# Two-layer conditioned trunk: state-space and forget-gated attention mixing, then gated FFN

A Trainium2 kernel in Tile, and a series of changes to it. Each change is traced through the code, then its result is given.

The kernel runs two layers over 512 tokens of width 1024, with activations kept as high and low F32R parts and each `gemm` step made of three products. `jobs` lists the GEMM work; `W` adds up PE time in microseconds and, at each `W.poll()`, steps side generators such as `ssm_quarter`, `ssm_ahead` and `ada_later`, which yield the delay until their next step. `tc.manual_schedule` keeps PE instructions in the order in which the code writes them, while semaphores order the engines around each tile. The state-space part runs in four quarters per layer: `sp` matmuls, a vector scan, `yp` matmuls, then `ztp` transposes. Layer 1's constants are computed during layer 0's FFN, stored in DRAM and reloaded, and all these work tiles share the 11 slots of tag `quad`.

## The inputs

The reference program's inputs, by name, type and shape:

~~~text
x: float32 [1, 512, 1024]
c: float32 [1, 1024]
w_ada: float32 [2, 1024, 6144]
b_ada: float32 [2, 6144]
g_pre_mix: float32 [2, 1024]
g_post_mix: float32 [2, 1024]
g_pre_ffn: float32 [2, 1024]
g_post_ffn: float32 [2, 1024]
w_in: float32 [2, 1024, 4104]
lam_re: float32 [2, 32, 64]
lam_im: float32 [2, 32, 64]
log_dt: float32 [2, 32]
b_re: float32 [2, 32, 64, 16]
b_im: float32 [2, 32, 64, 16]
c_re: float32 [2, 32, 16, 64]
c_im: float32 [2, 32, 16, 64]
d_skip: float32 [2, 512]
w_glu: float32 [2, 512, 512]
b_glu: float32 [2, 512]
b_f: float32 [2, 8]
w_pa: float32 [2, 512, 1024]
w_pb: float32 [2, 512, 1024]
w_o: float32 [2, 1024, 1024]
w_ffn_gate: float32 [2, 1024, 2816]
w_ffn_up: float32 [2, 1024, 2816]
w_ffn_down: float32 [2, 2816, 1024]
~~~

## The kernel

This version passes the check below. Parts that the changes do not touch are left out, as marked.

~~~python
import contextlib
import numpy as np
import concourse.bacc as bacc
import concourse.bass as bass
import concourse.tile as tile
from concourse import mybir
from concourse.bass_utils import run_bass_kernel_spmd
from concourse.masks import make_identity
F32 = mybir.dt.float32
F32R = mybir.dt.float32r
BF16 = mybir.dt.bfloat16
I32 = mybir.dt.int32
AF = mybir.ActivationFunctionType
ALU = mybir.AluOpType
PSUM = bass.MemoryType.PSUM
L, S, D, FF = 2, 512, 1024, 2816
KT = D // 128
FT = FF // 128
H = 8
NP = 16
ROUND = 12582912.0
VB_ADA, VG1, VG2, VG3, VG4, VBG, VBF, VD = 0, 48, 56, 64, 72, 80, 84, 85
NV = 89
class Weave:
    def __init__(self, tc):
        self.tc = tc
        self.t = 0.0
        self.side = []
    def add(self, gen, delay=0.0, lift=0):
        self.side.append([self.t + delay, gen, lift])
    def step(self, e):
        try:
            with self.tc.high_priority(offset=e[2]) if e[2] else contextlib.nullcontext():
                e[0] = self.t + next(e[1])
        except StopIteration:
            self.side.remove(e)
    def poll(self):
        for e in list(self.side):
            if e[0] <= self.t:
                self.step(e)
    def wait(self, cond):
        while not cond():
            e = min(self.side, key=lambda e: e[0])
            self.t = max(self.t, e[0])
            self.step(e)
# ... lines 46 to 58 left out
def trunk(tc, a, out, dbg=None):
    nc = tc.nc
    v, g, sc, te = nc.vector, nc.gpsimd, nc.scalar, nc.tensor
    W = Weave(tc)
    def mm(o, lhsT, rhs, **kw):
        te.matmul(o, lhsT, rhs, **kw)
        n = rhs.free_size()
        if any(kw.get("tile_position", (0, 0))):
            W.t += 0.025
        else:
            W.t += n / 2400 * (1 if rhs.dtype != F32 else 2 if kw.get("is_transpose") else 4)
    with contextlib.ExitStack() as ctx:
        ctx.enter_context(tc.manual_schedule(engines={mybir.EngineType.PE}))
        cp = ctx.enter_context(tc.tile_pool(name="cp", bufs=1))
        wp = ctx.enter_context(tc.tile_pool(name="wp", bufs=2))
        bp = ctx.enter_context(tc.tile_pool(name="bp", bufs=1))
        qp = ctx.enter_context(tc.tile_pool(name="qp", bufs=11))
        tp = ctx.enter_context(tc.tile_pool(name="tp", bufs=4))
        sp = ctx.enter_context(tc.tile_pool(name="sp", bufs=4))
        pg = ctx.enter_context(tc.tile_pool(name="pg", bufs=4, space=PSUM))
        ps = ctx.enter_context(tc.tile_pool(name="ps", bufs=2, space=PSUM))
        def slot(i, dt=F32, name="b", shape=(128, 4, 512)):
            return bp.tile(list(shape), dt, tag=f"slot{i}", name=name)
        def quad(shape=(128, 2, 512), dt=F32, name="p"):
            return qp.tile(list(shape), dt, tag="quad", name=name)
        def tmp(shape=(128, 512), dt=F32, name="t"):
            return tp.tile(list(shape), dt, tag="tmp", name=name)
        def ch(name="c"):
            return tp.tile([128, 2, 256], F32, tag="ch", name=name, bufs=4)
        def half(name="f"):
            return tp.tile([128, 256], F32, tag="half", name=name, bufs=3)
        def gps(name="gp"):
            return pg.tile([128, 512], F32, tag="g", name=name)
        def mps(name="mp"):
            return ps.tile([128, 512], F32, tag="m", name=name)
        def aps(name="ap"):
            return ps.tile([128, 512], F32, tag="s", name=name)
        xT = cp.tile([128, KT, S], F32, name="xT")
        vec = cp.tile([128, L, NV], F32, name="vec")
        lam = cp.tile([128, 3, L * NP], F32, name="lam")
        cc = cp.tile([128, KT], F32, name="cc")
# ... lines 100 to 104 left out
        ident = cp.tile([128, 128], F32, name="ident")
        make_identity(nc, ident)
        ones = cp.tile([128, 32], F32, name="ones")
        g.memset(ones, 1.0)
        eye4 = cp.tile([128, 128], F32, name="eye4")
# ... lines 110 to 112 left out
        cond = cp.tile([128, KT], F32, name="cond")
        sc.activation(cond, cc, AF.Silu)
        mod = cp.tile([128, L, 48], F32, name="mod")
        modg = cp.tile([128, L, 4, 8], F32, name="modg")
        hbg = cp.tile([128, L, 4], F32, name="hbg")
        v.tensor_scalar(hbg, vec[:, :, VBG:VBG + 4], 0.5, None, ALU.mult)
        have = set()
        def derive(l, m, c0, c1):
            sl = mod[:, l, 8 * m + c0:8 * m + c1]
            def gv(at):
                return vec[:, l, at + c0:at + c1]
            if m == 1:
# ... lines 125 to 151 left out
        def ada_later(ns, pace):
            for n in ns:
                l, m = divmod(n, 6)
                for hf in range(2):
                    acc = sp.tile([128, 512], F32, tag="acc", name="acc", bufs=1)
                    for q in range(4):
                        w = wp.tile([128, 1024], F32, tag="wraw", name="aw", bufs=3)
                        nc.sync.dma_start(w, a["w_ada"][n - 2, hf, q])
                        for i in range(2):
                            kt = 2 * q + i
                            wk = w[:, 512 * i:512 * i + 512]
                            if kt == 0:
                                v.tensor_scalar(acc, wk, cond[:, 0:1], None, ALU.mult)
                            else:
                                v.scalar_tensor_tensor(acc, wk, cond[:, kt:kt + 1], acc, ALU.mult, ALU.add)
                        yield pace if q < 3 else pace + 2.0
                    p = aps("adap")
                    av = acc.rearrange("p (m j i) -> p m j i", m=4, j=4)
                    for j in range(4):
                        mm(p[32 * j:32 * j + 32, 0:128], ones, av[:, :, j, :], start=True, stop=True,
                           tile_position=(0, 32 * j))
                    tr = tmp([128, 128], name="adat")
                    v.transpose(tr, p[:, 0:128])
                    c0, c1 = 4 * hf, 4 * hf + 4
                    v.tensor_tensor(mod[:, l, 8 * m + c0:8 * m + c1],
                                    tr.rearrange("p (m r) -> p m r", r=32)[:, :, 0],
                                    vec[:, l, 8 * m + c0:8 * m + c1], ALU.add)
                    derive(l, m, c0, c1)
        def unit(src, n=1024, at=None, lo_eng=None, pin=False):
            raw = wp.tile([128, 1024], F32, tag="wraw", name="wraw", bufs=3)
            nc.sync.dma_start(raw[:, 0:n], src)
            if at is None:
                w = wp.tile([128, 2, 1024], F32R, tag="wpair", name="wpair", bufs=3)
# ... lines 185 to 192 left out
        def at_quads():
            return quad([128, 1024], F32R, "khi"), quad([128, 1024], F32R, "klo")
        def at_slot(i):
            t = slot(i, F32R, "kept", (128, 2, 1024))
            return t[:, 0], t[:, 1]
        ALL = slice(0, 512)
        HALF = (slice(0, 256), slice(256, 512))
        def gemm(p, w, xs, kts, off=0, first=True, last=True, cs=ALL):
            hi, lo = w
            n = len(kts)
            for i, kt in enumerate(kts):
                c = off + 128 * i
                xh, xl = (x[:, cs] for x in xs(kt))
                mm(p[:, cs], hi[:, c:c + 128], xh, start=(first and i == 0), stop=False)
                mm(p[:, cs], hi[:, c:c + 128], xl, start=False, stop=False)
                mm(p[:, cs], lo[:, c:c + 128], xh, start=False, stop=(last and i == n - 1))
                if cs is ALL or i % 2:
                    W.poll()
        def split_x(hi, lo, src):
            sc.copy(hi, src)
            v.tensor_tensor(lo, src, hi.bitcast(F32), ALU.subtract)
        def kpair(ts):
            return lambda kt: (ts[0][kt // 4][:, kt % 4], ts[1][kt // 4][:, kt % 4])
        H_PRIO = [300, 200, 100, 0]
        X_ENG = "vvgg"
        def rms_sums(sqs, n):
# ... lines 219 to 225 left out
            m, y, t1, t2 = (sp.tile([128, nt], F32, tag=x, name=x, bufs=2) for x in ("nm", "ny", "nt", "nu"))
            yi = sp.tile([128, nt], I32, tag="nyi", name="nyi", bufs=2)
# ... lines 228 to 240 left out
        def rms_rows(yf, n):
            y, f = yf
            q = mps("rbp")
            for t in range(n // 128):
                mm(q[:, 128 * t:128 * t + 128], y[:, t:t + 1].to_broadcast([128, 128]), ident,
                   is_transpose=True, start=True, stop=True)
            return q, f
        def rms_bcast(rows, n):
            rb = half("rb") if n == 256 else tmp(name="rb")
            sc.mul(rb, rows[0][:, 0:n], rows[1])
            return rb
        def add_sq(acc, src, k, e=None):
            n = src.shape[-1]
            if k == 0:
                sc.activation(acc, src, AF.Square)
            else:
                t = half("sqt") if n == 256 else tmp(name="sqt")
                sc.activation(t, src, AF.Square)
                (e or g).tensor_tensor(acc, acc, t, ALU.add)
        def new_h(r):
            t = [slot(i, F32R, "h") for i in r]
            return [t[0], t[2]], [t[1], t[3]]
# ... lines 263 to 288 left out
            def __init__(self, r):
                self.r, self.hs, self.made = r, None, [0, 0]
            def ready(self, hf, j=4):
                W.wait(lambda: self.made[hf] >= j)
# ... lines 293 to 348 left out
        def small(name):
            return cp.tile([128, L * NP], F32, name=name)
        bank = []
        def sm():
            t, n = bank
            bank[1] = n + 1
            return t[n % 64 // 32][:, n % 32]
        def TT(x, y, op):
            o = sm()
            v.tensor_tensor(o, x, y, op)
            return o
        def TS(x, s1, op0, s2=None, op1=None):
            o = sm()
            if op1 is None:
                v.tensor_scalar(o, x, s1, None, op0)
            else:
                v.tensor_scalar(o, x, s1, s2, op0, op1)
            return o
        def STT(x, s, y, op0, op1):
            o = sm()
            v.scalar_tensor_tensor(o, x, s, y, op0, op1)
            return o
        def rnd(x, scale):
            k = TS(x, scale, ALU.mult)
            k = TS(k, ROUND, ALU.add)
            return TS(k, ROUND, ALU.subtract)
# ... lines 375 to 388 left out
        def cmul(xr, xi, yr, yi):
            re = TT(TT(xr, yr, ALU.mult), TT(xi, yi, ALU.mult), ALU.subtract)
            im = TT(TT(xr, yi, ALU.mult), TT(xi, yr, ALU.mult), ALU.add)
            return re, im
        def unitize(xr, xi):
            n = TT(TT(xr, xr, ALU.mult), TT(xi, xi, ALU.mult), ALU.add)
            f = TS(n, -0.5, ALU.mult, 1.5, ALU.add)
            return TT(xr, f, ALU.mult), TT(xi, f, ALU.mult)
        rho4 = small("rho4")
        f0 = [small("f0r"), small("f0i")]
        lpw = [cp.tile([128, L * NP, 3], F32, name=f"lpw{i}") for i in range(2)]
        lpn = [cp.tile([128, L * NP, 3], F32, name=f"lpn{i}") for i in range(2)]
        lpd = [cp.tile([128, L * NP, 4], F32, name=f"lpd{i}") for i in range(2)]
        head = cp.tile([128, 2, L * NP, 8], F32, name="head")
        phs = [[small(f"ph{k}{i}") for i in range(2)] for k in range(4)]
        def ssm_small():
            bank[:] = [[quad([128, 32, L * NP], name="bank") for _ in range(2)], 0]
            held = quad([128, 32, L * NP], name="held")
            lre = held[:, 0]
            v.tensor_scalar(lre, lam[:, 0], -1e-4, None, ALU.min)
# ... lines 409 to 428 left out
            v.tensor_copy(e, expf(ar))
            yield
            p = TS(z, 1.0 / 362880, ALU.mult)
            for c in (-1.0 / 5040, 1.0 / 120, -1.0 / 6):
# ... lines 433 to 441 left out
            v.tensor_copy(c1[1], ci)
            yield
            lp = [[lpd[i][:, :, 3 - k] for i in range(2)] for k in range(4)]
            for i in range(2):
# ... lines 446 to 450 left out
            for k in range(3):
                for i in range(2):
                    v.tensor_copy(lpw[i][:, :, k], lp[k][i])
                    v.tensor_scalar(lpn[i][:, :, k], lp[k][i], -1.0, None, ALU.mult)
            yield
            n = TT(TT(lre, lre, ALU.mult), TT(lam[:, 1], lam[:, 1], ALU.mult), ALU.add)
            inv = sm()
# ... lines 458 to 464 left out
            e2 = TT(e, e, ALU.mult)
            v.tensor_tensor(rho4, e2, e2, ALU.mult)
            cr, ci = unitize(*cmul(c1[0], c1[1], c1[0], c1[1]))
            v.memset(head[:, 0, :, 0], 1.0)
            v.memset(head[:, 1, :, 0], 0.0)
            for k in range(7):
                cr, ci = unitize(*cmul(cr, ci, cr, ci))
                if k < 3:
                    rotate(v, head, [cr, ci], 1 << k, L * NP)
                else:
                    v.tensor_copy(phs[k - 3][0], cr)
                    v.tensor_copy(phs[k - 3][1], ci)
        def rotate(e, tab, ph, n, npr):
            sh = [128, 2, npr, n]
            pb = [x.unsqueeze(1).unsqueeze(3).to_broadcast(sh) for x in ph]
            xy = quad([128, 2, 2, npr, n], name="rt")
            x, y = xy[:, 0], xy[:, 1]
            src = tab[:, :, :, 0:n]
            e.tensor_tensor(x, src, pb[0], ALU.mult)
            e.tensor_tensor(y, src, pb[1], ALU.mult)
            e.tensor_tensor(tab[:, 0, :, n:2 * n], x[:, 0], y[:, 1], ALU.subtract)
            e.tensor_tensor(tab[:, 1, :, n:2 * n], x[:, 1], y[:, 0], ALU.add)
        def ssm_consts(l, q):
            ps4 = slice(NP * l + 4 * q, NP * l + 4 * q + 4)
            C = quad([128, 1024], name="C")
            bc = C[:, 0:256].rearrange("p (k a b) -> p k a b", k=4, a=4)
            b0 = C[:, 256:512].rearrange("p (k a g b) -> p k a g b", k=2, a=4, g=2)
            cxy = C[:, 512:768].rearrange("p (i k a b) -> p i k a b", i=2, k=2, a=4)
            cf = C[:, 768:896].rearrange("p (k a b) -> p k a b", k=2, a=4)
            nc.sync.dma_start(bc, a["bc"][:, l, q])
            def halves(tile, k0, k1):
                for h in range(2):
                    yield slice(64 * h, 64 * h + 64), tile[64 * h:64 * h + 64, :, k0:k1, h, :]
            def pmul(e, w, pw, pn, n, re, im, k0):
                sh = [128, 4, n, 16]
                wb = [w[:, i].unsqueeze(2).to_broadcast(sh) for i in range(2)]
                pb = [x[:, ps4].unsqueeze(3).to_broadcast(sh) for x in pw]
                qb = [x[:, ps4].unsqueeze(3).to_broadcast(sh) for x in pn]
                xy = quad([128, 4, 4, n, 16], name="pm")
                e.tensor_tensor(xy[:, 0], wb[0], pb[0], ALU.mult)
                e.tensor_tensor(xy[:, 1], wb[1], pb[1], ALU.mult)
                e.tensor_tensor(xy[:, 2], wb[0], qb[1], ALU.mult)
                e.tensor_tensor(xy[:, 3], wb[1], qb[0], ALU.mult)
                for pr, o in halves(re, k0, k0 + n):
                    e.tensor_tensor(o, xy[pr, 0], xy[pr, 1], ALU.subtract)
                for pr, o in halves(im, k0, k0 + n):
                    e.tensor_tensor(o, xy[pr, 2], xy[pr, 3], ALU.add)
            B = quad([128, 2, 4, 4, 2, 16], name="B")
            g.memset(B, 0.0)
            pmul(g, bc[:, 0:2], lpd, lpd, 4, B[:, 0], B[:, 1], 0)
            v.memset(b0, 0.0)
            for h in range(2):
                pr = slice(64 * h, 64 * h + 64)
                v.tensor_copy(b0[pr, :, :, h, :], bc[pr, 0:2])
            f = [f0[i][:, ps4].unsqueeze(1).unsqueeze(3).to_broadcast([128, 2, 4, 16]) for i in range(2)]
            v.tensor_tensor(cxy[:, 0], bc[:, 2:4], f[0], ALU.mult)
            v.tensor_tensor(cxy[:, 1], bc[:, 2:4], f[1], ALU.mult)
            v.tensor_tensor(cf[:, 0], cxy[:, 0, 0], cxy[:, 1, 1], ALU.subtract)
            v.tensor_tensor(cf[:, 1], cxy[:, 0, 1], cxy[:, 1, 0], ALU.add)
            G = quad([128, 2, 4, 4, 2, 16], name="G")
            g.memset(G, 0.0)
            pmul(v, cf, lpw, lpn, 3, G[:, 0], G[:, 1], 1)
            for h in range(2):
                pr = slice(64 * h, 64 * h + 64)
                v.tensor_copy(G[pr, 0, :, 0, h, :], cf[pr, 0])
                v.tensor_scalar(G[pr, 1, :, 0, h, :], cf[pr, 1], -1.0, None, ALU.mult)
            T = quad([128, 2, 4, 128], name="T")
            g.tensor_copy(T[:, :, :, 0:8], head[:, :, ps4])
            for k in range(4):
                rotate(g, T, [phs[k][i][:, ps4] for i in range(2)], 8 << k, 4)
            yield WAIT["b"][l]
            blt = quad([128, 2, 4, 128], name="blt")
            for i in range(2):
                p = mps("bltp")
                for j in range(4):
                    mm(p[:, 128 * j:128 * j + 128], B[:, i, j].rearrange("p a b c -> p (a b c)"),
                       ident, is_transpose=True, start=True, stop=True)
                sc.copy(blt[:, i].rearrange("p a b -> p (a b)"), p)
            yield WAIT["g"][l]
            M = quad([128, 2, 4, 128], name="M")
            g.memset(M[:, 0], 0.0)
            p = mps("mtp")
            for im in range(2):
                for j in range(4):
                    mm(p[32 * j:32 * j + 32, 0:128], b0[:, im, j].rearrange("p b c -> p (b c)"),
                       G[:, im, j].rearrange("p a b c -> p (a b c)"), start=(im == 0), stop=(im == 1),
                       tile_position=(0, 32 * j))
            row = tmp([128, 128], name="row")
            v.scalar_tensor_tensor(row, eye4, vec[:, l, VD + q:VD + q + 1], p[:, 0:128], ALU.mult, ALU.add)
            for r in range(4):
                for j in range(4):
                    sc.copy(M[32 * r:32 * r + 32, 0, j, 32 * r:128], row[32 * j:32 * j + 32, 0:128 - 32 * r])
            sc.copy(M[:, 1], rho4[:, ps4].unsqueeze(2).to_broadcast([128, 4, 128]))
            g.memset(M[:, 1, :, 0:1], 0.0)
            return (blt, G, T, M), (B.rearrange("p i a b c d -> p i (a b c d)"), C.rearrange("p (i a) -> p i a", i=2))
        saved = []
        def ssm_ahead(l):
            for q in range(4):
                kept, _ = yield from ssm_consts(l, q)
                at = tc.dram_tile([4, 128, 1024], F32, name=f"ssm{q}")
                for i, t in enumerate(kept):
                    g.dma_start(at[i], t.rearrange("p a b c d e -> p (a b c d e)" if i == 1 else "p a b c -> p (a b c)"))
                saved.append(at)
                yield WAIT["a"]
        def ssm_load(q):
            t = [quad([128, 2, 4, 4, 2, 16] if i == 1 else [128, 2, 4, 128], name=n)
                 for i, n in enumerate(("blt", "G", "T", "M"))]
            for i in (0, 2, 3, 1):
                nc.sync.dma_start(t[i].rearrange("p a b c d e -> p (a b c d e)" if i == 1 else "p a b c -> p (a b c)"),
                                  saved[q][i])
            spare = quad(name="w"), quad(name="rx")
            for x in spare:
                g.memset(x[:, 0, 0:1], 0.0)
            return t, spare
        def ssm_quarter(l, q, st):
            if l == 0:
                (blt, G, T, M), spare = yield from ssm_consts(l, q)
            else:
                (blt, G, T, M), spare = st.pop("ssm", None) or ssm_load(q)
            while "U" not in st:
                yield 0.5
            U = st["U"]
            S_ = []
            for i in range(2):
                p = aps("sp")
                for j in range(4):
                    mm(p[:, 128 * j:128 * j + 128], blt[:, i, j], U[:, 4 * q + j], start=True, stop=True)
                S_.append(p)
            tq = [T[:, i].rearrange("p a b -> p (a b)") for i in range(2)]
            w, x = spare
            v.tensor_tensor(w[:, 0], S_[0], tq[0], ALU.mult)
            v.tensor_tensor(x[:, 1], S_[0], tq[1], ALU.mult)
            v.tensor_tensor(x[:, 0], S_[1], tq[1], ALU.mult)
            v.tensor_tensor(w[:, 1], S_[1], tq[0], ALU.mult)
            v.tensor_tensor(w[:, 0], w[:, 0], x[:, 0], ALU.add)
            v.tensor_tensor(w[:, 1], w[:, 1], x[:, 1], ALU.subtract)
            rho = M[:, 1].rearrange("p a b -> p (a b)")
            for i in range(2):
                v.tensor_tensor_scan(w[:, i], rho, w[:, i], 0.0, ALU.mult, ALU.add)
            if l and q < 3:
                st["ssm"] = ssm_load(q + 1)
            X, x = blt, x.rearrange("p i (a b) -> p i a b", a=4)
            g.memset(X[:, :, :, 0:1], 0.0)
            sv = [w[:, i].rearrange("p (a b) -> p a b", a=4)[:, :, 0:127] for i in range(2)]
            tv = [T[:, i, :, 0:127] for i in range(2)]
            Xs, xs = [X[:, i, :, 1:128] for i in range(2)], [x[:, i, :, 0:127] for i in range(2)]
            v.tensor_tensor(Xs[0], sv[0], tv[0], ALU.mult)
            v.tensor_tensor(xs[0], sv[1], tv[1], ALU.mult)
            v.tensor_tensor(Xs[0], Xs[0], xs[0], ALU.subtract)
            v.tensor_tensor(Xs[1], sv[0], tv[1], ALU.mult)
            v.tensor_tensor(xs[1], sv[1], tv[0], ALU.mult)
            v.tensor_tensor(Xs[1], Xs[1], xs[1], ALU.add)
            if q < 3:
                W.add(ssm_quarter(l, q + 1, st), 9.0 if l else 0.0)
            yield WAIT["x"][l]
            p = mps("yp")
            for j in range(4):
                o = p[:, 128 * j:128 * j + 128]
                mm(o, U[:, 4 * q + j], M[:, 0, j], start=True, stop=False)
                for i in range(2):
                    mm(o, X[:, i, j], G[:, i, j].rearrange("p a b c -> p (a b c)"), start=False, stop=(i == 1))
            zn = M[:, 1].rearrange("p j (a b) -> p j a b", a=4)
            sc.activation(zn.rearrange("p j a b -> p a j b"),
                          p.rearrange("p (a j b) -> p a j b", a=4, j=4), AF.Gelu_apprx_tanh)
            yield WAIT["z"][l]
            p = mps("ztp")
            for j in range(4):
                mm(p[:, 128 * j:128 * j + 128], M[:, 1, j], ident, is_transpose=True, start=True, stop=True)
            z = st["z"]
            sc.copy(z[:, q].rearrange("p (c j) -> p j c", j=4), p.rearrange("p (j c) -> p j c", j=4))
            st["nz"] = q + 1
            if (l, q) == (0, 3):
                W.add(ada_later([2, 3, 4], 4.0))
        def u_chunks(st, un, u_slot):
            U = slot(u_slot, name="U", shape=(128, NP, 128))
            for q in range(4):
                p = mps("utp")
                for j in range(4):
                    mm(p[:, 128 * j:128 * j + 128], un[:, 4 * q + j].rearrange("p a b -> p (a b)"),
                       ident, is_transpose=True, start=True, stop=True)
                sc.copy(U[:, 4 * q:4 * q + 4].rearrange("p a b -> p (a b)"), p)
                if q < 3:
                    yield 1.2
            yield 1.5
            st["U"] = U
        jobs = []
        def job(cost, n, prep, body):
            jobs.append((cost, (n, n) if isinstance(n, int) else n, prep, body))
        def tok_part(p, w, hx, q, lhs_cols, ks=(0, 1)):
            for kk in ks:
# ... lines 655 to 665 left out
            def body(q, w):
                if q == 0:
                    box.extend(gps("tokp") for _ in range(4))
                tok_part(box, w, st["hx"], q, lhs_cols)
                if q == 3:
                    evac(box)
            for q in range(4):
                job(5.2, 1, lambda q=q: unit(src[q]), lambda w, q=q: body(q, w))
        def chunk_cols(x, j):
            return x.rearrange("p (c j) -> p j c", j=4)[:, j]
        def u_done(st, R, p):
            un = slot(R[7], name="un", shape=(128, NP, 4, 32))
            for j in range(4):
                sc.copy(un[:, :, j], p[j].rearrange("p (a b) -> p a b", b=32))
            W.add(u_chunks(st, un, R[8]), 1.0)
        def qk_evac(st, m, p, cs):
            if m < 4:
                sc.activation(st["q"][:, m, cs], p[:, cs], AF.Copy, scale=-0.125)
            else:
                sc.copy(st["k"][:, m - 4, cs], p[:, cs])
        def qk_src(l, m):
            return a["w_q"][l, m] if m < 4 else a["w_k"][l, m - 4]
        def start_ssm(l, R, st):
            st["z"] = slot(R[9], name="z")
            st["nz"] = 0
            W.add(ssm_quarter(l, 0, st), SSMD if l == 0 else 0.0)
        def forget(l, st, fw):
            p = gps("fp")
            for kt in range(KT):
                xh, xl = st["hx"](kt)
                mm(p, fw[:, kt], xh, start=(kt == 0), stop=False)
                mm(p, fw[:, kt], xl, start=False, stop=(kt == KT - 1))
            fa, fb, fc = (tmp([8, 512], name=n) for n in ("fa", "fb", "fc"))
            sc.activation(fb, p[32:40, :], AF.Identity, bias=vec[32:40, l, VBF:VBF + 1])
            v.tensor_tensor(fa, p[0:8, :], fb, ALU.add)
# ... lines 701 to 704 left out
            v.tensor_tensor(fa, fa, fb, ALU.subtract)
            v.tensor_tensor_scan(fc, ones[0:8, 0:1].to_broadcast([8, 512]), fa, 0.0, ALU.mult, ALU.add)
            st["cum"] = tc.dram_tile([8, 512], F32, name=f"cumd{l}")
            nc.sync.dma_start(st["cum"], fc)
        def f_weights(l):
            fraw = sp.tile([128, KT, 8], F32, tag="fraw", name="fraw", bufs=1)
            nc.sync.dma_start(fraw, a["w_f"][l])
            fw = wp.tile([128, KT, 128], F32R, tag="wraw", name="fw", bufs=3)
            g.memset(fw.bitcast(F32), 0.0)
            sc.copy(fw[:, :, 0:8], fraw)
            v.tensor_tensor(fw[:, :, 32:40], fraw, fw[:, :, 0:8].bitcast(F32), ALU.subtract)
            return fw
        def attention(l, st):
# ... lines 718 to 720 left out
            def decay(hp):
                cb = cbs[hp] = [tmp(name="cb") for _ in range(2)]
                for e in range(2):
                    nc.sync.dma_start(cb[e], st["cum"][2 * hp + e:2 * hp + e + 1, :].to_broadcast([128, 512]))
            qk_of = {}
            def split_heads(hp):
# ... lines 727 to 738 left out
            def scores(hp, i):
# ... lines 740 to 754 left out
                for e in range(2):
                    s = ss[e]
                    mn, rs, rr = (sp.tile([128, 1], F32, tag=t, name=t) for t in ("mn", "rs", "rr"))
# ... lines 758 to 820 left out
        def mix_jobs(l, R, st, done, nxt):
            def f_job(at):
                if at == FP[l]:
                    job(3.5, 0, lambda: f_weights(l), lambda fw: forget(l, st, fw))
            for m in range(done, 8):
                def body(w, m=m):
                    p = gps("qkp")
                    gemm(p, w, st["hx"], range(KT))
                    qk_evac(st, m, p, ALL)
                job(5.2, 1, lambda m=m: unit(qk_src(l, m)), body)
                f_job(m)
            def v_evac(p):
                st["v"] = slot(R[6], name="v")
                for t in range(4):
                    sc.copy(st["v"][:, t], p[t])
# ... lines 836 to 838 left out
            def ga_body(w, m):
# ... lines 840 to 842 left out
                if m >= 4:
                    ma.append(tp.tile([128, 512], F32, tag="ch", name="ma", bufs=4))
# ... lines 845 to 875 left out
            def pa_body(w, m0):
                for i in range(2):
                    p = gps("pap")
                    gemm(p, w, lambda kt: (yh[kt], yl[kt]), range(4), off=512 * i)
                    o = ma[m0 + i]
                    v.scalar_tensor_tensor(o, o, 1.0, p, ALU.add, ALU.mult)
                if m0 == 6:
                    st["pa"] = True
            sgs = []
            def gb_body(w, m):
                if m % 4 == 0:
                    t = slot(R[8 + m // 4], name="sg")
                    sgs.extend(t[:, i] for i in range(4))
                p = gps("gbp")
                gemm(p, w, st["hx"], range(KT))
                sc.activation(sgs[m], p, AF.Tanh, scale=0.5)
# ... lines 892 to 897 left out
            def pb_body(w, m0):
# ... lines 899 to 903 left out
                for m in (m0, m0 + 1):
                    p = gps("pbp")
                    gemm(p, w, lambda kt: (ah[kt][:, 0], ah[kt][:, 1]), range(4), off=512 * (m % 2))
                    t = tmp(name="mg")
                    v.scalar_tensor_tensor(t, sgs[m], 1.0, p, ALU.add, ALU.mult)
                    v.tensor_tensor(t, t, ma[m], ALU.add)
# ... lines 910 to 915 left out
            def wo_end(p, hf, m, k, end):
                y_tile(l, 0, o_st["y"], o_st["acc"], p, m, k, HALF[hf])
                if end:
                    W.add(finish(l, 0, o_st["y"], o_st["acc"], hf, nxt), WAIT["y"][0])
            def wo_four(ws):
                W.wait(lambda: (l, 2) in have)
                o_st["y"] = [slot(R[4 + i], name="y") for i in range(2)]
                o_st["acc"] = tmp(name="sq")
                p = [gps("wop") for _ in range(4)]
                for k0, k1 in ((0, 6), (6, 8)):
# ... lines 926 to 931 left out
            def wo_body(w, hf, m, k, end):
                if hf == 0:
                    o_st[m] = w
                p = gps("wop")
                gemm(p, o_st[m], kpair(ms), range(KT), cs=HALF[hf])
                wo_end(p, hf, m, k, end)
            def wo_unit(m):
                return unit(a["w_o"][l, m], at=at_slot(R[{0: 6, 2: 8, 5: 7, 6: 9}[m]]) if m in (0, 2, 5, 6) else at_quads(),
                            lo_eng=eng[LO_O[m]])
            job(10.4, 0, lambda: [wo_unit(m) for m in range(4)], wo_four)
            for m in range(4, 8):
                job(2.6, 0, lambda m=m: wo_unit(m), lambda w, m=m: wo_body(w, 0, m, m, m == 7))
            for k, m in enumerate((1, 0, 5, 3, 2, 6, 4, 7)):
                job(2.6, 0, None, lambda _, k=k, m=m: wo_body(None, 1, m, k, k == 7))
        def ffn_jobs(l, R, prev, nxt):
            act = {}
            def hx(kt):
                return kpair(prev.hs)(kt)
            def new_act(f):
                if f == 4 or f >= 16:
                    act[f] = quad(dt=F32R, name="act")
                    return
                n = f if f < 4 else f - 1 if f < 8 else f - 8
                if n % 2 == 0:
                    t = slot(R[n // 2], F32R, "act", (128, 2, 2, 512))
                    act[f], act[f + 1] = t[:, 0], t[:, 1]
            def silu(pa, cs):
                t = tmp([128, cs.stop - cs.start], name="sil")
                sc.activation(t, pa[:, cs], AF.Silu)
                return t
            def joined(f, t, pb, cs):
                t2 = tmp([128, cs.stop - cs.start], name="actf")
                v.tensor_tensor(t2, t, pb[:, cs], ALU.mult)
                split_x(act[f][:, 0, cs], act[f][:, 1, cs], t2)
            kept = {}
            def pair_first(ws, hf):
                cs = HALF[hf]
                if hf == 0:
                    kept[0], kept[1] = ws[0:2], ws[2:4]
                    for f in range(4):
                        new_act(f)
                p = [[gps("gtp"), gps("upp")] for f in range(2)]
                for j in range(4):
                    prev.ready(hf, j + 1)
                    for f in range(2):
                        for i in range(2):
                            kts = range(2 * j, 2 * j + 2)
                            gemm(p[f][i], [x[:, 256 * j:] for x in kept[f][i]], hx, kts, first=(j == 0),
                                 last=(j == 3), cs=cs)
                    W.poll()
                for f in range(2):
                    joined(f, silu(p[f][0], cs), p[f][1], cs)
            def one(f, ws, cs):
                pa = gps("gtp")
                gemm(pa, ws[0], hx, range(KT), cs=cs)
                t = silu(pa, cs)
                pb = gps("upp")
                gemm(pb, ws[1], hx, range(KT), cs=cs)
                joined(f, t, pb, cs)
            def kept_one(f, ws, hf):
                if hf == 0:
                    kept[f] = ws
                    if f == 4:
                        new_act(f)
                one(f, kept[f], HALF[hf])
            def gu(f, at):
                return [unit(a[w][l, f], at=at[i]() if at[i] else None, lo_eng=eng[LO_F[f][i]])
                        for i, w in enumerate(("w_gate", "w_up"))]
            def in_r(i):
                return lambda: at_slot(R[i])
            job(10.4, (1, 0), lambda: gu(0, [at_quads, at_quads]) + gu(1, [at_quads, None]), lambda ws: pair_first(ws, 0))
            job(5.2, (2, 0), lambda: gu(4, [None, None]), lambda ws: kept_one(4, ws, 0))
            job(5.2, 0, lambda: gu(2, [at_quads, at_quads]), lambda ws: kept_one(2, ws, 0))
            job(5.2, 0, lambda: gu(3, [in_r(2), in_r(3)]), lambda ws: kept_one(3, ws, 0))
            job(10.4, (0, 1), None, lambda _: pair_first(None, 1))
            job(5.2, (0, 2), None, lambda _: kept_one(4, None, 1))
            job(5.2, 0, None, lambda _: kept_one(2, None, 1))
            job(5.2, 0, None, lambda _: kept_one(3, None, 1))
            box = {}
            def gate(w, f):
                p = gps("gtp")
                gemm(p, w, hx, range(KT))
                box[f] = silu(p, ALL)
                if f == 5 and l == 0:
                    W.add(ssm_ahead(1))
                if f == 6 and l == 0:
                    W.add(ada_later(range(5, 12), 3.6))
            def up(w, f):
                new_act(f)
                p = gps("upp")
                gemm(p, w, hx, range(KT))
                joined(f, box.pop(f), p, ALL)
            d_st = {}
            def ax(kt):
                return act[kt][:, 0], act[kt][:, 1]
            def d_unit(m, k0, k1, at=None):
                return unit(a["w_down"][l, m, :, 128 * k0:128 * k1], 128 * (k1 - k0), at=at)
            def down_first(w, m):
                if m == 0:
                    d_st["y"] = [slot(R[4 + j], name="y") for j in range(2)]
                p = gps("dnp")
                gemm(p, w, ax, range(8))
                sc.copy(d_st["y"][m // 4][:, m % 4], p)
            for f in range(5, FT):
                job(5.2, 1, lambda f=f: unit(a["w_gate"][l, f]), lambda w, f=f: gate(w, f))
                if f == 8:
                    for m in range(KT):
                        job(5.2, 1, lambda m=m: d_unit(m, 0, 8), lambda w, m=m: down_first(w, m))
                job(5.2, 1, lambda f=f: unit(a["w_up"][l, f]), lambda w, f=f: up(w, f))
            cuts = [(8, 15), (15, 22)]
            def down(w, m, i, k, cs):
                if (m, i) == (0, 0):
                    W.wait(lambda: (l, 5) in have)
                    d_st["acc"] = tmp(name="sq")
                if i == 0:
                    box["p"] = gps("dnp")
# ... lines 1048 to 1055 left out
            def half_down(w, hf, m, i, end):
                if hf == 0:
                    dk[m, i] = w
                down(dk[m, i], m, i, m, HALF[hf])
                if end:
                    W.add(finish(l, 1, d_st["y"], d_st["acc"], hf, nxt), WAIT["y"][1])
            def kept_at(m, i):
                return at_slot(R[2 * m - 2 + i]) if m < 6 else at_quads() if m == 6 else None
            for hf in range(2):
                for m in range(4, KT):
                    for i in range(2):
                        job(2.3, (hf == 0, hf) if m == 7 else 0,
                            None if hf else lambda m=m, i=i: d_unit(m, *cuts[i], at=kept_at(m, i)),
                            lambda w, hf=hf, m=m, i=i: half_down(w, hf, m, i, (m, i) == (7, 1)))
        def first_jobs(l, R, prev, st):
            kept = {}
            def first4(ws, hf):
                cs = HALF[hf]
                if hf == 0:
                    st["q"] = slot(R[4], name="q")
                    for m in range(4):
                        kept[m] = ws[m]
                p = [gps("qkp") for _ in range(4)]
                for j in range(4):
                    prev.ready(hf, j + 1)
                    for m in range(4):
                        gemm(p[m], [x[:, 256 * j:] for x in kept[m]], st["hx"], range(2 * j, 2 * j + 2),
                             first=(j == 0), last=(j == 3), cs=cs)
                for m in range(4):
                    qk_evac(st, m, p[m], cs)
            def body(w, hf, m):
                if (hf, m) == (0, 4):
                    st["k"] = slot(R[5], name="k")
                if hf == 0:
                    kept[m] = w
                p = gps("qkp")
                gemm(p, kept[m], st["hx"], range(KT), cs=HALF[hf])
                qk_evac(st, m, p, HALF[hf])
            def w_unit(m):
                return unit(qk_src(l, m), at=at_slot(R[m]) if m > 5 else None if m == 2 else at_quads(), lo_eng=eng[LO_Q[m]])
            for hf in range(2):
                job(10.4, ((1, 0), (0, 1))[hf], None if hf else lambda: [w_unit(m) for m in range(4)],
# ... lines 1098 to 1101 left out
            tok_jobs(a["w_u"][l], st, chunk_cols, lambda p: u_done(st, R, p))
        WARM = [40, 20, 0, 0, 0]
        SSMQ = [1, 1, 0, 2]
        smalls = ssm_small()
        ACQ = 0
        FP = [3, 34]
        ORD = [0, 0, 0]
        eng = {"g": g, "v": v}
        LO_F = ["gv", "gv", "gg", "gg", "vv"]
        LO_O = "vgvgvvvg"
        LO_Q = "gggggggg"
        NXT = 0
        SSMD = 25.0
        w_next = None
        WAIT = {"h": (8.0, 8.0), "y": (2.0, 2.0), "f": (8.0, 8.0), "b": (13.0, 14.0), "g": (2.0, 2.0), "x": (13.0, 13.0),
                "z": (5.0, 6.0), "s": (4.2, 4.2), "t": (5.0, 5.6), "o": (2.6, 2.6), "m": (3.0, 3.0), "n": (2.5, 2.5),
                "a": 4.0}
        R = list(range(10))
        st = {}
        def warm(n):
            if n:
                p = mps("warm")
                for _ in range(n):
                    mm(p[:, 0:128], ident, ident, start=True, stop=True)
        warm(WARM[0])
        acc = [tmp(name="sq") for _ in range(2)]
        for k in range(KT):
            e = k % 2
            t = acc[e] if k < 2 else tmp(name="sqt")
            if e and k < 7:
                v.tensor_tensor(t, xT[:, k], xT[:, k], ALU.mult)
            else:
# ... lines 1134 to 1143 left out
        for q in range(4):
# ... lines 1145 to 1148 left out
            if q < ACQ:
                w = w_next or unit(a["w_u"][0, q], lo_eng=g)
                with tc.issue_after(ic):
                    w_next = unit(a["w_u"][0, q + 1], lo_eng=g)
            else:
                w = w_next or unit(a["w_u"][0, q], lo_eng=g)
                w_next = None
            warm(WARM[q + 1])
            if q < 3 and ORD[q] == 0:
                ada_first(q + 1)
            tok_part(pu, w, st["hx"], q, chunk_cols, (0,))
            if q < 3 and ORD[q] == 1:
                ada_first(q + 1)
            tok_part(pu, w, st["hx"], q, chunk_cols, (1,))
# ... lines 1163 to 1166 left out
        for l in range(L):
# ... lines 1168 to 1175 left out
            R = R[6:10] + R[0:6]
        W.run(jobs)
        W.wait(lambda: not W.side)
def pack(inp):
    f = {k: np.asarray(x) for k, x in inp.items()}
    o = {}
    def tiles(w):
        l, k, m = w.shape
        w = w.reshape(l, k // 128, 128, m // 128, 128).transpose(0, 3, 2, 1, 4)
        return np.ascontiguousarray(w.reshape(l, m // 128, 128, k))
    def pairs(w):
        t = tiles(w)
        l, m, p, k = t.shape
        t = t.reshape(l, m // 2, 2, p, k).transpose(0, 1, 3, 2, 4)
        return np.ascontiguousarray(t.reshape(l, m // 2, p, 2 * k))
    def wide(w):
        w = w.reshape(L, 4, 2, 128, 512).transpose(0, 1, 3, 2, 4)
        return np.ascontiguousarray(w.reshape(L, 4, 128, 1024))
# ... lines 1194 to 1215 left out
    vec = np.zeros((128, L, NV), np.float32)
    def cols(at, w):
        n = w.shape[1] // 128
        vec[:, :, at:at + n] = w.reshape(L, n, 128).transpose(2, 0, 1)
    cols(VB_ADA, f["b_ada"])
    cols(VG1, f["g_pre_mix"])
# ... lines 1222 to 1228 left out
    def gs(w):
        w = w.reshape((L, NP, 2, 64) + w.shape[3:])
        w = np.moveaxis(w, (2, 3), (0, 1))
        return w.reshape((128,) + w.shape[2:])
# ... lines 1233 to 1239 left out
def kernel(**inputs):
# ... lines 1241 to 1243 left out
    for name, arr in packed.items():
        arrays[f"in_{name}_dram"] = arr
        args[name] = nc.dram_tensor(f"in_{name}_dram", arr.shape, mybir.dt.from_np(arr.dtype),
                                    kind="ExternalInput").ap()
    out = nc.dram_tensor("out_0_dram", (128, KT, S), F32, kind="ExternalOutput").ap()
# ... lines 1249 to 1254 left out
~~~

## The check

Each version is built for the chip and then run in the instruction-level simulator with its race detector on. The run must end, and the outputs must be finite and agree with the reference within bounds. A version can fail by a data race (a PSUM bank conflict among them), a semaphore race, a deadlock, NaN or inf, wrong values, a read of memory that it has not written, or a refusal by the build. The simulator fills memory that was never written with NaN and refuses most reads of bytes that still belong to an earlier tile. Tile gives a tile its slot at its first write; tiles of one tag take their slots in the order in which the code first writes them, while other ready work may be reordered; a deadlock over slots is found when the kernel is built.

## Change 1, to the kernel above

~~~diff
--- before.py
+++ after.py
@@ -591,7 +591,7 @@
                     mm(p[:, 128 * j:128 * j + 128], blt[:, i, j], U[:, 4 * q + j], start=True, stop=True)
                 S_.append(p)
             tq = [T[:, i].rearrange("p a b -> p (a b)") for i in range(2)]
-            w, x = spare
+            w, x = quad(name="w"), quad(name="rx")
             v.tensor_tensor(w[:, 0], S_[0], tq[0], ALU.mult)
             v.tensor_tensor(x[:, 1], S_[0], tq[1], ALU.mult)
             v.tensor_tensor(x[:, 0], S_[1], tq[1], ALU.mult)
~~~

The change makes `ssm_quarter` take two fresh `quad` tiles for `w` and `x` in both layers, instead of the `spare` pair it is handed. Two things are to be checked: whether every element of the new `w` and `rx` tiles is written before it is read, and whether the 11 slots of tag `quad` can serve the added tiles in first-write order without a circular wait.

The first four vector writes fill `w[:, 0]`, `x[:, 1]`, `x[:, 0]` and `w[:, 1]`, 512 columns each. Both tiles are therefore whole before the in-place add reads them. `xs[0]` and `xs[1]` are also written before they are read, so no unwritten element is used.

In layer 0, `B` and `C` are done with at the `bltp` and `mtp` matmuls. A quarter's `sp` comes at least 13.0 + 2.0 after its start, behind the previous `yp` at 13.0. Its six tiles then stand beside one older `M`.

In layer 1, quarter q starts at least 18.0 after quarter q-2, whose `yp` is due at 13.0 and so precedes `sp` of q on PE. Held are `M` of q-2, three tiles of q-1 and four of q; `w` and `rx` make 10. `ssm_load(q + 1)` wants four more, and the vector work of q frees `T`, `w` and `rx` without a new slot: 1 + 3 + 3 + 4 = 11. The memset-only `spare` pair follows once `ztp` frees the old `M`. No wait points at later PE work.

Verdict: it passes the check.

Result: the version passed the check.

## Change 2, to the kernel above

~~~diff
--- before.py
+++ after.py
@@ -549,7 +549,7 @@
                     mm(p[32 * j:32 * j + 32, 0:128], b0[:, im, j].rearrange("p b c -> p (b c)"),
                        G[:, im, j].rearrange("p a b c -> p (a b c)"), start=(im == 0), stop=(im == 1),
                        tile_position=(0, 32 * j))
-            row = tmp([128, 128], name="row")
+            row = C[:, 896:1024]
             v.scalar_tensor_tensor(row, eye4, vec[:, l, VD + q:VD + q + 1], p[:, 0:128], ALU.mult, ALU.add)
             for r in range(4):
                 for j in range(4):
~~~

The change places `row` in columns 896 to 1023 of the `C` tile instead of in a tile of tag `tmp`. Two things are to be checked: whether those columns of `C` hold nothing else until the sixteen `sc.copy` reads of `row` are done, and whether the `quad` slots suffice when `C` stays live in `ssm_ahead` until those copies.

`C` has 1024 columns: `bc` takes 0 to 255, `b0` 256 to 511, `cxy` 512 to 767 and `cf` 768 to 895. The single `v.scalar_tensor_tensor` writes all 128 remaining columns on 128 partitions, and each of the sixteen `sc.copy` reads stays inside them. In layer 0 the same tile later serves as `x`, and `x[:, 1]` covers columns 512 to 1023. That write is to a tile whose earlier readers are tracked, so it waits for the copies. The columns are free for `row`.

No `quad` tile is first written between `g.memset(M[:, 0], 0.0)` and the last copy, and no yield lies there. In `ssm_ahead`, with `B` done after `bltp`, the generator holds `C`, `G`, `T`, `blt` and `M`, five of 11. The release of `C` already needed the `mtp` matmuls that read `b0`; now it also needs one vector instruction and sixteen ScalarE copies, all written before any later slot request. In layer 0 `C` stayed live as `x` anyway. No circular wait arises.

Verdict: it passes the check.

Result: the version passed the check.

## Change 3, on top of change 1

~~~diff
--- before.py
+++ after.py
@@ -549,22 +549,22 @@
                     mm(p[32 * j:32 * j + 32, 0:128], b0[:, im, j].rearrange("p b c -> p (b c)"),
                        G[:, im, j].rearrange("p a b c -> p (a b c)"), start=(im == 0), stop=(im == 1),
                        tile_position=(0, 32 * j))
-            row = tmp([128, 128], name="row")
+            row = C[:, 896:1024]
             v.scalar_tensor_tensor(row, eye4, vec[:, l, VD + q:VD + q + 1], p[:, 0:128], ALU.mult, ALU.add)
             for r in range(4):
                 for j in range(4):
                     sc.copy(M[32 * r:32 * r + 32, 0, j, 32 * r:128], row[32 * j:32 * j + 32, 0:128 - 32 * r])
             sc.copy(M[:, 1], rho4[:, ps4].unsqueeze(2).to_broadcast([128, 4, 128]))
             g.memset(M[:, 1, :, 0:1], 0.0)
-            return (blt, G, T, M), (B.rearrange("p i a b c d -> p i (a b c d)"), C.rearrange("p (i a) -> p i a", i=2))
+            return blt, G, T, M
         saved = []
         def ssm_ahead(l):
             for q in range(4):
-                kept, _ = yield from ssm_consts(l, q)
+                kept = yield from ssm_consts(l, q)
                 at = tc.dram_tile([4, 128, 1024], F32, name=f"ssm{q}")
                 for i, t in enumerate(kept):
                     g.dma_start(at[i], t.rearrange("p a b c d e -> p (a b c d e)" if i == 1 else "p a b c -> p (a b c)"))
-                saved.append(at)
+                saved.append(at); print("saved",q,W.t)
                 yield WAIT["a"]
         def ssm_load(q):
             t = [quad([128, 2, 4, 4, 2, 16] if i == 1 else [128, 2, 4, 128], name=n)
@@ -572,15 +572,12 @@
             for i in (0, 2, 3, 1):
                 nc.sync.dma_start(t[i].rearrange("p a b c d e -> p (a b c d e)" if i == 1 else "p a b c -> p (a b c)"),
                                   saved[q][i])
-            spare = quad(name="w"), quad(name="rx")
-            for x in spare:
-                g.memset(x[:, 0, 0:1], 0.0)
-            return t, spare
+            return t
         def ssm_quarter(l, q, st):
             if l == 0:
-                (blt, G, T, M), spare = yield from ssm_consts(l, q)
+                blt, G, T, M = yield from ssm_consts(l, q)
             else:
-                (blt, G, T, M), spare = st.pop("ssm", None) or ssm_load(q)
+                blt, G, T, M = st.pop("ssm", None) or ssm_load(q)
             while "U" not in st:
                 yield 0.5
             U = st["U"]
@@ -603,7 +600,7 @@
                 v.tensor_tensor_scan(w[:, i], rho, w[:, i], 0.0, ALU.mult, ALU.add)
             if l and q < 3:
                 st["ssm"] = ssm_load(q + 1)
-            X, x = blt, x.rearrange("p i (a b) -> p i a b", a=4)
+            X, x = quad([128, 2, 4, 128], name="X"), quad([128, 2, 4, 128], name="rx")
             g.memset(X[:, :, :, 0:1], 0.0)
             sv = [w[:, i].rearrange("p (a b) -> p a b", a=4)[:, :, 0:127] for i in range(2)]
             tv = [T[:, i, :, 0:127] for i in range(2)]
@@ -615,7 +612,7 @@
             v.tensor_tensor(xs[1], sv[1], tv[0], ALU.mult)
             v.tensor_tensor(Xs[1], Xs[1], xs[1], ALU.add)
             if q < 3:
-                W.add(ssm_quarter(l, q + 1, st), 9.0 if l else 0.0)
+                W.add(ssm_quarter(l, q + 1, st))
             yield WAIT["x"][l]
             p = mps("yp")
             for j in range(4):
~~~

The change puts `row` in `C`, drops `spare`, gives `X` and the second `rx` fresh `quad` tiles, removes the 9.0 delay before the next quarter, and adds a print. Two things are to be checked: whether columns 896 to 1023 of `C` are free for `row`, and whether tiles first written after `ssm_load(q + 1)` get `quad` slots without waiting on later PE work.

`bc`, `b0`, `cxy` and `cf` fill columns 0 to 895 of `C`, and `row` is written whole in 896 to 1023 before the sixteen `sc.copy` reads. `C` is no longer handed on as a work tile, so this place holds. The print acts only while building.

In layer 1 each next quarter is due at the following poll, while `yp` of quarter 0 is due 13.0 later. With `U` and `st["ssm"]` present, a quarter runs from `sp` to `W.add` without a yield, and its eight `sp` matmuls count 8 × 128 / 2400 × 4 = 1.7. PE order is `sp` of quarters 0, 1, 2, 3, then `yp` of 0.

When quarter 1 writes `xs[0]`, the 11 slots hold `G`, `M`, `X` of quarter 0, `G`, `T`, `M`, `w`, `X` of quarter 1 and `G`, `T`, `M` of quarter 2. `rx` is the twelfth. Quarter 0 frees its slots through `yp`, behind `sp` of 3. That needs a `blt` first written after this `rx`. Quarter 1 needs `rx` itself; quarter 2 needs a later `w`. The circle closes.

Verdict: it deadlocks.

Result: the version deadlocked.

~~~text
DeadlockException: Deadlock detected!
Tile wpair_8951 (needed by I-8952, InstTensorCopy from kernel.py::187) is waiting for a slot of tag 'wpair' (without tag= or offset=, a tile's tag is its name) of pool 'wp' (bufs=3); all of that tag's slots are held by wpair_8627, wpair_8685, wpair_8854.
Tile rx_8772 (needed by I-8775, InstTensorTensor from kernel.py::609) is waiting for a slot of tag 'quad' of pool 'qp' (bufs=11); all of that tag's slots are held by G_8498, G_8721, G_8764, M_8500, M_8723, M_8766, T_8722, T_8765, X_8728, X_8771, w_8753.
Tile wraw_9058 (needed by I-9059, InstDMACopy from kernel.py::182) is waiting for a slot of tag 'wraw' (without tag= or offset=, a tile's tag is its name) of pool 'wp' (bufs=3); all of that tag's slots are held by wraw_8949, wraw_8995, wraw_9027.
[cut]
~~~

## Change 4, to the kernel above

~~~diff
--- before.py
+++ after.py
@@ -572,15 +572,12 @@
             for i in (0, 2, 3, 1):
                 nc.sync.dma_start(t[i].rearrange("p a b c d e -> p (a b c d e)" if i == 1 else "p a b c -> p (a b c)"),
                                   saved[q][i])
-            spare = quad(name="w"), quad(name="rx")
-            for x in spare:
-                g.memset(x[:, 0, 0:1], 0.0)
-            return t, spare
+            return t
         def ssm_quarter(l, q, st):
             if l == 0:
                 (blt, G, T, M), spare = yield from ssm_consts(l, q)
             else:
-                (blt, G, T, M), spare = st.pop("ssm", None) or ssm_load(q)
+                (blt, G, T, M), spare = st.pop("ssm", None) or ssm_load(q), None
             while "U" not in st:
                 yield 0.5
             U = st["U"]
@@ -591,7 +588,7 @@
                     mm(p[:, 128 * j:128 * j + 128], blt[:, i, j], U[:, 4 * q + j], start=True, stop=True)
                 S_.append(p)
             tq = [T[:, i].rearrange("p a b -> p (a b)") for i in range(2)]
-            w, x = spare
+            w, x = spare or (quad(name="w"), quad(name="rx"))
             v.tensor_tensor(w[:, 0], S_[0], tq[0], ALU.mult)
             v.tensor_tensor(x[:, 1], S_[0], tq[1], ALU.mult)
             v.tensor_tensor(x[:, 0], S_[1], tq[1], ALU.mult)
@@ -615,7 +612,7 @@
             v.tensor_tensor(xs[1], sv[1], tv[0], ALU.mult)
             v.tensor_tensor(Xs[1], Xs[1], xs[1], ALU.add)
             if q < 3:
-                W.add(ssm_quarter(l, q + 1, st), 9.0 if l else 0.0)
+                W.add(ssm_quarter(l, q + 1, st))
             yield WAIT["x"][l]
             p = mps("yp")
             for j in range(4):
~~~

The change stops `ssm_load` from reserving `spare`, allocates `w` and `rx` at use in layer 1, and starts each next quarter without the 9.0 delay. Two things are to be checked: whether the PE order of successive quarters lets every `quad` slot be released before a matmul ahead of that release needs it, and whether layer 0 still receives usable `B` and `C` views as `w` and `x`.

`W.add(ssm_quarter(l, q + 1, st))` makes the next quarter due at the following poll, while the current one yields 13.0 before `yp`. In layer 1 the loads are already written and `U` exists, so PE receives `sp` of quarters 0, 1, 2 and 3 before `yp` of 0. The Trainium skill's page "TensorE: Matmul & The Clock Gate" states that matmuls start and end in program order.

`X` is `blt`, so quarters 0 and 1 each keep `blt`, `G` and `M` for `yp`: six slots. Quarter 2 holds `blt`, `G`, `T`, `M` and `w`: 11. Its `rx`, first written by the product into `x[:, 1]`, finds none. `T` and `w` of quarter 2 are freed only after `rx` is used. The other nine wait for `yp` matmuls, all behind `sp` of 3, whose `blt` comes from the `ssm_load(q + 1)` written after this `rx`. Each waits for the other.

Layer 0 is unharmed: the `B` and `C` views form a true tuple, both [128, 2, 512], and `or` takes them. The build still cannot place layer 1.

Verdict: it deadlocks.

Result: the version deadlocked.

~~~text
DeadlockException: Deadlock detected!
Tile wpair_8935 (needed by I-8936, InstTensorCopy from kernel.py::187) is waiting for a slot of tag 'wpair' (without tag= or offset=, a tile's tag is its name) of pool 'wp' (bufs=3); all of that tag's slots are held by wpair_8619, wpair_8677, wpair_8838.
Tile rx_8785 (needed by I-8787, InstTensorTensor from kernel.py::593) is waiting for a slot of tag 'quad' of pool 'qp' (bufs=11); all of that tag's slots are held by G_8490, G_8713, G_8754, M_8492, M_8715, M_8756, T_8755, blt_8489, blt_8712, blt_8753, w_8784.
Tile wraw_9042 (needed by I-9043, InstDMACopy from kernel.py::182) is waiting for a slot of tag 'wraw' (without tag= or offset=, a tile's tag is its name) of pool 'wp' (bufs=3); all of that tag's slots are held by wraw_8933, wraw_8979, wraw_9011.
[cut]
~~~

## Change 5, on top of change 1

~~~diff
--- before.py
+++ after.py
@@ -549,18 +549,18 @@
                     mm(p[32 * j:32 * j + 32, 0:128], b0[:, im, j].rearrange("p b c -> p (b c)"),
                        G[:, im, j].rearrange("p a b c -> p (a b c)"), start=(im == 0), stop=(im == 1),
                        tile_position=(0, 32 * j))
-            row = tmp([128, 128], name="row")
+            row = C[:, 896:1024]
             v.scalar_tensor_tensor(row, eye4, vec[:, l, VD + q:VD + q + 1], p[:, 0:128], ALU.mult, ALU.add)
             for r in range(4):
                 for j in range(4):
                     sc.copy(M[32 * r:32 * r + 32, 0, j, 32 * r:128], row[32 * j:32 * j + 32, 0:128 - 32 * r])
             sc.copy(M[:, 1], rho4[:, ps4].unsqueeze(2).to_broadcast([128, 4, 128]))
             g.memset(M[:, 1, :, 0:1], 0.0)
-            return (blt, G, T, M), (B.rearrange("p i a b c d -> p i (a b c d)"), C.rearrange("p (i a) -> p i a", i=2))
+            return blt, G, T, M
         saved = []
         def ssm_ahead(l):
             for q in range(4):
-                kept, _ = yield from ssm_consts(l, q)
+                kept = yield from ssm_consts(l, q)
                 at = tc.dram_tile([4, 128, 1024], F32, name=f"ssm{q}")
                 for i, t in enumerate(kept):
                     g.dma_start(at[i], t.rearrange("p a b c d e -> p (a b c d e)" if i == 1 else "p a b c -> p (a b c)"))
@@ -572,15 +572,12 @@
             for i in (0, 2, 3, 1):
                 nc.sync.dma_start(t[i].rearrange("p a b c d e -> p (a b c d e)" if i == 1 else "p a b c -> p (a b c)"),
                                   saved[q][i])
-            spare = quad(name="w"), quad(name="rx")
-            for x in spare:
-                g.memset(x[:, 0, 0:1], 0.0)
-            return t, spare
+            return t
         def ssm_quarter(l, q, st):
             if l == 0:
-                (blt, G, T, M), spare = yield from ssm_consts(l, q)
+                blt, G, T, M = yield from ssm_consts(l, q)
             else:
-                (blt, G, T, M), spare = st.pop("ssm", None) or ssm_load(q)
+                blt, G, T, M = st.pop("ssm", None) or ssm_load(q)
             while "U" not in st:
                 yield 0.5
             U = st["U"]
~~~

The change places `row` in columns 896 to 1023 of `C` and removes the unused `spare` tiles from `ssm_consts`, `ssm_load` and `ssm_quarter`. Two things are to be checked: whether the `quad` slots can serve all tiles in their new first-write order with `C` live until `row` is read, and whether no other view of `C` overlaps `row` while it is in use.

In `ssm_consts`, `M` is the last `quad` tile first written, and `mtp`, `row` and the sixteen copies follow without a yield. There `C`, `G`, `T`, `blt` and `M` are five tiles, and the end of `C` depends only on work already written. In layer 0 `sp` follows the previous `yp` (13.0 + 2.0 against 13.0), so `blt`, `G`, `T`, `M`, `w` and `rx` meet at most one older `M`.

In layer 1 the starts lie at least 9.0 apart, so `yp` of quarter q-2, at 13.0, precedes `sp` of q at 18.0 or later. One `M` of q-2, `blt`, `G`, `M` of q-1 and four tiles of q make 8; `w` and `rx` make 10. The four loads for q+1 are served as vector work frees `T`, `w` and `rx`: 1 + 3 + 3 + 4 = 11. No slot waits for later PE work.

The other views of `C` end at column 895, where `cf` stops. `row` is written whole before it is read, and `C` no longer becomes `x`, so nothing overlaps it.

Verdict: it passes the check.

Result: the version passed the check.

## Change 6, on top of change 5

~~~diff
--- before.py
+++ after.py
@@ -549,7 +549,7 @@
                     mm(p[32 * j:32 * j + 32, 0:128], b0[:, im, j].rearrange("p b c -> p (b c)"),
                        G[:, im, j].rearrange("p a b c -> p (a b c)"), start=(im == 0), stop=(im == 1),
                        tile_position=(0, 32 * j))
-            row = C[:, 896:1024]
+            row = tmp([128, 128], name="row")
             v.scalar_tensor_tensor(row, eye4, vec[:, l, VD + q:VD + q + 1], p[:, 0:128], ALU.mult, ALU.add)
             for r in range(4):
                 for j in range(4):
@@ -564,7 +564,7 @@
                 at = tc.dram_tile([4, 128, 1024], F32, name=f"ssm{q}")
                 for i, t in enumerate(kept):
                     g.dma_start(at[i], t.rearrange("p a b c d e -> p (a b c d e)" if i == 1 else "p a b c -> p (a b c)"))
-                saved.append(at)
+                saved.append(at); print("saved",q,W.t)
                 yield WAIT["a"]
         def ssm_load(q):
             t = [quad([128, 2, 4, 4, 2, 16] if i == 1 else [128, 2, 4, 128], name=n)
@@ -600,7 +600,7 @@
                 v.tensor_tensor_scan(w[:, i], rho, w[:, i], 0.0, ALU.mult, ALU.add)
             if l and q < 3:
                 st["ssm"] = ssm_load(q + 1)
-            X, x = blt, x.rearrange("p i (a b) -> p i a b", a=4)
+            X, x = quad([128, 2, 4, 128], name="X"), quad([128, 2, 4, 128], name="rx")
             g.memset(X[:, :, :, 0:1], 0.0)
             sv = [w[:, i].rearrange("p (a b) -> p a b", a=4)[:, :, 0:127] for i in range(2)]
             tv = [T[:, i, :, 0:127] for i in range(2)]
@@ -612,7 +612,7 @@
             v.tensor_tensor(xs[1], sv[1], tv[0], ALU.mult)
             v.tensor_tensor(Xs[1], Xs[1], xs[1], ALU.add)
             if q < 3:
-                W.add(ssm_quarter(l, q + 1, st), 9.0 if l else 0.0)
+                W.add(ssm_quarter(l, q + 1, st))
             yield WAIT["x"][l]
             p = mps("yp")
             for j in range(4):
@@ -1014,6 +1014,7 @@
                 if f == 6 and l == 0:
                     W.add(ada_later(range(5, 12), 3.6))
             def up(w, f):
+                print("up",l,f,W.t)
                 new_act(f)
                 p = gps("upp")
                 gemm(p, w, hx, range(KT))
~~~

The change returns `row` to a `tmp` tile, gives `X` and the second `rx` fresh `quad` tiles, removes the 9.0 delay before the next quarter, and adds prints. Two things are to be checked: whether `X` and `rx`, first written after `ssm_load(q + 1)`, can obtain `quad` slots, and whether undelayed quarters leave the `yp` matmuls placed on PE where they can still release the slots later tiles need.

In each layer 1 quarter before the last, from `w` on, the `quad` tiles are first written in this order: `w`, `rx`, then `blt`, `T`, `M`, `G` of the next quarter, then `X` and the second `rx`. Follow it to the second `rx` of quarter 1. Quarter 0 keeps `G`, `M` and `X` for `yp`. Quarter 1 keeps `G`, `T`, `M`, `w` and `X`. Quarter 2 has `G`, `T` and `M`, its `blt` being free after `sp`. That is 3 + 5 + 3 = 11, and the write of `xs[0]` needs a twelfth slot.

`T` and `w` of quarter 1 are freed only by the products that use `rx`; quarter 2's tiles need its own `w`, later in the order. What remains is `yp` of quarter 0, due 13.0 after its vector work, while quarters 1, 2 and 3 are each due at the next poll. So `sp` of quarter 3 stands ahead of `yp` on PE. It reads a `blt` loaded after this `rx`. `rx` waits for `yp`, `yp` for `sp`, `sp` for `blt`, and `blt` for `rx`. `row` in `tmp` and the prints play no part.

Verdict: it deadlocks.

Result: the version deadlocked.

~~~text
DeadlockException: Deadlock detected!
Tile wpair_8959 (needed by I-8960, InstTensorCopy from kernel.py::187) is waiting for a slot of tag 'wpair' (without tag= or offset=, a tile's tag is its name) of pool 'wp' (bufs=3); all of that tag's slots are held by wpair_8635, wpair_8693, wpair_8862.
Tile rx_8780 (needed by I-8783, InstTensorTensor from kernel.py::609) is waiting for a slot of tag 'quad' of pool 'qp' (bufs=11); all of that tag's slots are held by G_8506, G_8729, G_8772, M_8508, M_8731, M_8774, T_8730, T_8773, X_8736, X_8779, w_8761.
Tile wraw_9066 (needed by I-9067, InstDMACopy from kernel.py::182) is waiting for a slot of tag 'wraw' (without tag= or offset=, a tile's tag is its name) of pool 'wp' (bufs=3); all of that tag's slots are held by wraw_8957, wraw_9003, wraw_9035.
[cut]
~~~
